# A change to a kernel

A Trainium2 kernel in Tile. Each change is traced through the code before it is run; then its result is given, and at the end why.

## The inputs

From the reference program:

~~~python
D_MODEL = 1024
BATCH = 1
SEQ = 256
DEPTH = 1
D_MIX = D_MODEL
D_LRU = D_MIX // 2
D_ATTN = D_MIX - D_LRU
N_LRU_BLOCKS = 8
LRU_BLOCK = D_LRU // N_LRU_BLOCKS
CONV_WIDTH = 4
LRU_C = 8.0
N_HEADS = 8
HEAD_DIM = D_ATTN // N_HEADS
MOBA_BLOCK = 256
MOBA_TOPK = 3
Q_CHUNK = 32
REL_BUCKETS = 32
REL_MAX_DIST = 128
N_GROUPS = 4
EXPERTS_PER_GROUP = 8
N_EXPERTS = N_GROUPS * EXPERTS_PER_GROUP
EXPERT_TOPK = 2
D_EXPERT = 256
MOE_ROWS = 128
LN_EPS = 1e-5
DEEPNORM_ALPHA = (2.0 * DEPTH) ** 0.25
DEEPNORM_BETA = (8.0 * DEPTH) ** -0.25
N_MOD = 6
D_IN_PROJ = 2 * D_LRU + 3 * D_ATTN
kernel_name = 'hymba_rglru_moba_hmoe_deepnorm_layer'
~~~

The reference program's inputs, by name, type and shape:

~~~text
x: float32 [1, 256, 1024]
c: float32 [1, 1024]
w_ada: float32 [1, 1024, 6144]
b_ada: float32 [1, 6144]
w_in: float32 [1, 1024, 2560]
conv_w: float32 [1, 4, 512]
conv_b: float32 [1, 512]
w_gate_a: float32 [1, 8, 64, 64]
b_gate_a: float32 [1, 8, 64]
w_gate_x: float32 [1, 8, 64, 64]
b_gate_x: float32 [1, 8, 64]
lru_lambda: float32 [1, 512]
rel_bias: float32 [32, 8]
norm_lru_g: float32 [1, 512]
norm_attn_g: float32 [1, 512]
w_out: float32 [1, 1024, 1024]
ln1_g: float32 [1, 1024]
ln1_b: float32 [1, 1024]
w_router_group: float32 [1, 1024, 4]
b_router_group: float32 [1, 4]
w_router_expert: float32 [1, 1024, 32]
b_router_expert: float32 [1, 32]
w1: float32 [1, 32, 1024, 256]
w3: float32 [1, 32, 1024, 256]
w2: float32 [1, 32, 256, 1024]
ln2_g: float32 [1, 1024]
ln2_b: float32 [1, 1024]
~~~

## The kernel

This version passes the check below. Parts that the changes do not touch are left out, as marked.

~~~python
import math
from contextlib import ExitStack
import numpy as np
import concourse.bass as bass
import concourse.tile as tile
from concourse import mybir
from concourse._compat import with_exitstack
F32 = mybir.dt.float32
F32R = mybir.dt.float32r
BF = mybir.dt.bfloat16
I32 = mybir.dt.int32
U32 = mybir.dt.uint32
AF = mybir.ActivationFunctionType
OP = mybir.AluOpType
AX = mybir.AxisListType
PSUM = bass.MemoryType.PSUM
DRAM = bass.MemoryType.DRAM
S, D = 256, 1024
H, DH = 8, 64
NE, DE = 32, 256
KD = D // 128
EPS = 1e-5
ALPHA = 2.0 ** 0.25
LRU_C = 8.0
NEG = -1e30
NB = 32
MAXD = 128
NS, RS = 4, 9
U128, U64, U32N = 7, 8, 8
UA, UB, UC = 1, 1 + U128, 1 + U128 + U64
NU = 1 + U128 + U64 + U32N
class Pack:
    def __init__(self):
        self.cols, self.at, self.n = [], {}, 0
    def put(self, name, a):
        a = np.asarray(a)
        b = np.zeros((128, a.shape[1]), np.float32)
        b[:a.shape[0]] = a
        self.at[name] = (self.n, a.shape[1])
        self.n += a.shape[1]
        self.cols.append(b)
    def array(self):
        return np.ascontiguousarray(np.concatenate(self.cols, 1))
def buckets():
    rel = np.arange(384) - 127
    n = np.maximum(rel, 0)
    half = NB // 2
    big = half + np.floor(np.log(np.maximum(n, 1) / half) / math.log(MAXD / half) * half + 1e-9).astype(int)
    bucket = np.where(n < half, n, np.minimum(big, NB - 1))
    oh = np.zeros((NB + 1, 384))
    oh[bucket, np.arange(384)] = rel >= 0
    oh[NB] = rel < 0
    return oh
def shape_constants(k):
    p = np.arange(128)
    e = np.arange(NE)
    k.put("before", (p[:, None] < p[None, :]).astype(np.float32))
    k.put("e", np.tile(e, (128, 1)))
    k.put("grp", np.tile(e // 8, (128, 1)))
    k.put("seg", np.tile(np.concatenate([(e > 0)] * 3), (128, 1)))
    k.put("p", p[:, None])
    k.put("p2", 2 * p[:, None] + np.arange(2)[None, :])
def pack_inputs(i):
# ... lines 64 to 68 left out
    a.put("iota", np.tile(p, (128, 1)))
    a.put("slot", p[:, None] + 128 * np.arange(NU)[None, :])
    a.put("ubase", np.tile(128 * np.arange(NU), (128, 1)))
    prior = np.stack([i["b_router_expert"][0], np.repeat(i["b_router_group"][0], NE // 4)])
    a.put("prow", np.tile(prior.reshape(1, -1), (128, 1)))
# ... lines 74 to 94 left out
PAR = {"cw": 0, "cb": 16, "ba": 20, "bx": 24, "lam": 28, "gl": 32, "ga": 36}
def arrays_of(inputs):
    i = {k: np.asarray(v) for k, v in inputs.items()}
    a, b, wg, rb, ln = pack_inputs(i)
    r = {k: np.ascontiguousarray(i[k]) for k in ("x", "w_ada", "w_in", "w_out", "w1", "w3", "w2")}
    r["b_ada"] = np.ascontiguousarray(i["b_ada"].reshape(12, 512))
    r["pack_a"], r["pack_b"], r["w_gate"], r["rb"], r["ln"] = a.array(), b.array(), wg, rb, ln
    return r, a.at, b.at
@with_exitstack
def layer(ctx: ExitStack, tc: tile.TileContext, at_a, at_b, x, w_ada, b_ada, w_in, w_out, w1, w3, w2,
          pack_a, pack_b, w_gate, rb, ln, out, dbg=None):
    nc = tc.nc
    te, ve, se, ge, sy = nc.tensor, nc.vector, nc.scalar, nc.gpsimd, nc.sync
    dbg = dbg or {}
    def dump(name, ap):
        if name in dbg:
            sy.dma_start(dbg[name], ap)
    cst = ctx.enter_context(tc.tile_pool(name="cst", bufs=1))
    drm = ctx.enter_context(tc.tile_pool(name="drm", bufs=1, space=DRAM))
    ctx.enter_context(tc.manual_schedule())
    psc = ctx.enter_context(ExitStack())
    psa = psc.enter_context(tc.tile_pool(name="psa", bufs=1, space=PSUM, reuse_waits="tile"))
    psp = psc.enter_context(tc.tile_pool(name="psp", bufs=3, space=PSUM, reuse_waits="tile"))
    psx_ = ctx.enter_context(ExitStack())
    psx = psx_.enter_context(tc.tile_pool(name="psx", bufs=4, space=PSUM, side="right", reuse_waits="tile"))
    chain = ctx.enter_context(ExitStack())
    tmp = chain.enter_context(tc.tile_pool(name="tmp", bufs=2, side="right", reuse_waits="tile"))
    ch = chain.enter_context(tc.tile_pool(name="ch", bufs=1, side="right", reuse_waits="tile"))
    mox = ctx.enter_context(tc.tile_pool(name="mox", bufs=1))
    front = ctx.enter_context(ExitStack())
    misc = front.enter_context(tc.tile_pool(name="mis", bufs=1, reuse_waits="tile")).tile([128, 4096], F32, name="misc")
    early = ctx.enter_context(ExitStack())
    split_pool = early.enter_context(tc.tile_pool(name="spl", bufs=1, reuse_waits="tile"))
    ul = split_pool.tile([128, 2, KD, 256], F32R, name="ul")
    arena = cst.tile([128, 28672], F32, name="arena")
    X = arena[:, 20480:28672]
    def slot(i):
        return arena[:, i * 4096:(i + 1) * 4096]
    def t4(i):
        return X[:, 4096 + i * 1024:4096 + (i + 1) * 1024].rearrange("p (a b) -> p a b", a=4)
    turn = [0]
    def bank(pool=None):
        turn[0] += 1
        return (pool or (psx, psp)[turn[0] % 2]).tile([128, 512], F32, name="b")
    def abank():
        return psa.tile([128, 512], F32, name="a")
    xt = ch.tile([128, 2, D], F32, name="xt")
    pka = cst.tile([128, pack_a.shape[1]], F32, name="pka")
    pkb = ch.tile([128, pack_b.shape[1]], F32, name="pkb")
    wgt = misc[:, 0:1024]
    brows = misc[:, 2048:3072].rearrange("p (g n) -> p g n", g=2)
    def A(name):
        o, w = at_a[name]
        return pka[:, o:o + w]
    def K(name, rows=128):
        o, w = at_b[name]
        return pkb[:rows, o:o + w]
    def P(name, m, n=1):
        o = at_a["par"][0] + PAR[name] + m
        return pka[:, o:o + n]
# ... lines 155 to 157 left out
    def load(s, src):
        n, w = src.shape[1:]
        t = (slot(s) if isinstance(s, int) else s).rearrange("p (k n) -> p k n", k=n)
        for h in range(2):
            q = slice(h * n // 2, (h + 1) * n // 2)
            sy.dma_start(t[:, q], src[:, q])
        return t
    def load_vec(v, q, s):
        return load(s, ada[:, 4 * q:4 * q + 4, v * D:(v + 1) * D])
    def load_ada(g, q, s):
        return load(s, ada[:, 2 * q:2 * q + 2, g * 2048:(g + 1) * 2048])
    def load_win(j, s):
        return load(s, win[:, :, j * 512:(j + 1) * 512])
    def load_wo(j, s):
        return load(s, wov[:, 4 * j:4 * j + 4])
    se.dma_start(pka, pack_a)
    rbt = misc[:NB + 1, 3072:3464]
    sy.dma_start(xt[:, 0], x[0, 0:128])
    se.dma_start(rbt, rb)
    sy.dma_start(xt[:, 1], x[0, 128:256])
    AD, W = {}, {}
    V1 = {}
# ... lines 180 to 185 left out
    negh = cst.tile([128, 2], F32, name="negh")
    ve.memset(negh, -0.5)
    ones32 = ch.tile([128, 32], F32, name="ones32")
    ve.memset(ones32, 1.0)
    avg = ch.tile([128, 1], F32, name="avg")
    ve.memset(avg, 1.0 / (32 * 512))
    inv32 = ch.tile([128, 1], F32, name="inv32")
    ve.memset(inv32, 1.0 / 32)
    onesf = ch.tile([128, 128], F32, name="onesf")
    ge.memset(onesf, 1.0)
    oneb = ch.tile([128, 128], BF, name="oneb")
    ge.memset(oneb, 1.0)
    def rstd_of(dst, var):
        ve.tensor_scalar(dst, var, EPS, None, op0=OP.add)
        ge.tensor_tensor(dst, dst, negh[:, :dst.shape[1]], op=OP.pow)
    def stats(src):
        st = tmp.tile([128, 2, 6], F32, name="bst")
        mv = tmp.tile([128, 2], F32, name="bmv", bufs=4)
        rs = tmp.tile([128, 1], F32, name="brs", bufs=4)
        for h in range(2):
            ve.bn_stats(st[:, h], src[h] if isinstance(src, (list, tuple)) else src[:, h * 512:(h + 1) * 512])
        ve.bn_aggr(mv, st)
        rstd_of(rs, mv[:, 1:2])
        return mv, rs
    sil = ch.tile([128, KD], F32, name="sil")
    se.activation(sil, A("c"), AF.Tanh, scale=0.5)
    ve.tensor_scalar(sil, sil, 0.5, 0.5, op0=OP.mult, op1=OP.add)
    ve.tensor_mul(sil, sil, A("c"))
    cd = ch.tile([128, KD, 32], F32, name="cd")
    ve.tensor_copy(cd, sil[:, :, None].to_broadcast([128, KD, 32]))
    sel4 = ident[:, 0:128:32]
    pv = bank(psp)
    te.matmul(pv[:H, :384], rbt[:, 384:392], rbt[:, 0:384], start=True, stop=True)
    vr = misc[:H, 2048:2432]
    nx = ch.tile([128, 2, D], F32, name="nx")
    nxT = [bank(psx) for _ in range(4)]
    for i in range(2):
        mv, rs = stats(xt[:, i])
# ... lines 224 to 228 left out
    for b in range(4):
        q = slice(2 * b, 2 * b + 2)
        n = nxT[b].rearrange("p (k t) -> p k t", k=2)
        se.activation(ul[:, 0, q], n, AF.Copy)
        ve.tensor_copy(nT[:, q], n)
        ve.tensor_sub(ul[:, 1, q], n, ul[:, 0, q])
    ve.tensor_copy(vr, pv[:H, :384])
    vrd = drm.tile([H, 384], F32, name="vrd")
    se.dma_start(vrd, vr)
    T = X[:, 0:2048].rearrange("p (h j) -> p h j", h=H)
    hb = ch.tile([128, 8], F32, name="hb")
    ge.tensor_scalar(hb, P("ba", 0, 8), 0.5, None, op0=OP.mult)
    sp = ch.tile([128, 6, 4], F32, name="sp")
# ... lines 242 to 244 left out
    ve.tensor_tensor(a_, a_, lam, op=OP.max)
    se.activation(w_, a_, AF.Exp, scale=-1.0)
    ge.tensor_scalar(s_, w_, 2.0, None, op0=OP.add)
# ... lines 248 to 256 left out
    ge.tensor_scalar(acc_, acc_, 2.0, None, op0=OP.mult)
    ge.tensor_add(r_, r_, acc_)
    cs = ch.tile([128, 2, 4], F32, name="cs")
    ge.tensor_scalar(cs[:, 0], r_, -0.5 * LRU_C, None, op0=OP.mult)
    ge.tensor_scalar(cs[:, 1], r_, 0.5 * LRU_C, None, op0=OP.mult)
    def vec_cols(v):
        pa = abank()
        for k in range(KD):
            for j in range(4):
                te.matmul(pa[32 * j:32 * j + 32, 0:256], cd[:, k], V1[v, k // 4][:, k % 4, j * 256:(j + 1) * 256],
                          start=(k == 0), stop=(k == KD - 1), skip_group_check=True, tile_position=(0, 32 * j))
        r = tmp.tile([128, 256], F32, name="row", bufs=1)
        ve.tensor_copy(r, pa[:, 0:256])
        p = bank(psp if v else psx)
        for s in range(2):
            te.matmul(p[:, s:8:2], r[:, s * 128:(s + 1) * 128], sel4, start=True, stop=True)
        return p[:, 0:8]
    mod1 = ch.tile([128, 2, 8], F32, name="mod1")
# ... lines 275 to 277 left out
    def rows_of(w, scale=None):
        units.extend((w, k, scale) for k in range(KD))
    def ahead(n):
        while len(split) < min(n, len(units)):
            w, k, scale = units[len(split)]
            t = split_pool.tile([128, 2, 512], F32R, name="w", bufs=4)
            if scale is None:
                se.activation(t[:, 0], w[:, k], AF.Copy)
                ve.tensor_sub(t[:, 1], w[:, k], t[:, 0])
            else:
                se.activation(t[:, 0], w[:, k], AF.Copy, scale=scale[:, k:k + 1])
                ve.scalar_tensor_tensor(t[:, 1], w[:, k], scale[:, k:k + 1], t[:, 0], op0=OP.mult, op1=OP.subtract)
            split.append(t)
    def half(bs, m):
        return bs[m // 2][:, (m % 2) * 256:(m % 2) * 256 + 256]
    parts3 = ((0, 0), (0, 1), (1, 0))
    def proj_T(u, pool, after=None):
        bs = [bank(pool) for _ in range(2)]
        for k in range(KD):
            ahead(u + k + 4)
            t = split[u + k]
            for m in range(4):
                for a, b in parts3:
                    te.matmul(half(bs, m), t[:, a, m * 128:(m + 1) * 128], ul[:, b, k], start=(k + m % 2 + a + b == 0),
                              stop=(k == KD - 1 and a == 1), skip_group_check=True)
            if after:
                after(k)
        return bs
    rows_of(W["x"], mod1[:, 1])
    px = proj_T(0, psp)
    W["y"] = load_win(1, 0)
    sy.dma_start(pkb, pack_b)
    rows_of(W["y"])
    p = vec_cols(0)
    ahead(9)
    W["q"] = load_win(2, 3)
    sy.dma_start(wgt, w_gate)
    ge.memset(brows[:, 0], 0.0)
    sy.dma_start(brows[0:128:32, 0], b_ada[4:8])
    AD[1, 0] = load_ada(1, 0, 1)
    ve.tensor_add(mod1[:, 0], p, A("bcol")[:, 0:8])
    shd = misc[:, 3072:3328].rearrange("p (k n) -> p k n", k=KD)
    ve.tensor_copy(shd, mod1[:, 0, :, None].to_broadcast([128, KD, 32]))
    def u_part(k):
        se.activation(ul[:, 0, k], nT[:, k], AF.Identity, scale=mod1[:, 1, k:k + 1], bias=mod1[:, 0, k:k + 1])
        (ge if k % 2 else ve).tensor_scalar(nT[:, k], nT[:, k], mod1[:, 1, k:k + 1], mod1[:, 0, k:k + 1], op0=OP.mult,
                                            op1=OP.add)
        ve.tensor_sub(ul[:, 1, k], nT[:, k], ul[:, 0, k])
    u_part(0)
    u_part(1)
    pb = bank(psx)
    for k in range(KD):
        j = k % 4
        te.matmul(pb[32 * j:32 * j + 32], shd[:, k], W["x"][:, k], start=(k < 4), stop=(k >= 4), skip_group_check=True,
                  tile_position=(0, 32 * j))
    W["k"] = load_win(3, 2)
    sy.dma_start(T, bass.AP(tensor=vrd.tensor, offset=vrd.offset, ap=[[1, 128], [384, H], [1, 256]]))
    AD[1, 1] = load_ada(1, 1, 4)
    rowx = brows[:, 1]
    xb = ch.tile([128, 4], F32, name="xb")
    xl, xc = t4(0), t4(1)
    def shift(m):
        se.activation(xl[:, m], half(px, m), AF.Identity, bias=xb[:, m:m + 1])
    def conv(m):
        se.activation(xc[:, m], xl[:, m], AF.Identity, scale=P("cw", 12 + m), bias=P("cb", m))
        for j in range(1, 4):
            ve.scalar_tensor_tensor(xc[:, m, j:], xl[:, m, :S - j], P("cw", (3 - j) * 4 + m), xc[:, m, j:],
                                    op0=OP.mult, op1=OP.add)
    def after_y(k):
        if k < 6:
            u_part(k + 2)
        if k == 0:
            se.activation(rowx, pb, AF.Copy)
        elif k == 2:
            pb2 = bank(psp)
            for j in range(4):
                te.matmul(pb2[:, j:j + 1], rowx[:, j * 128:(j + 1) * 128], inv32, start=True, stop=True)
# ... lines 355 to 360 left out
    py = proj_T(8, psx, after_y)
# ... lines 362 to 365 left out
    trib = ch.tile([128, 128], BF, name="trib")
    ge.tensor_copy(trib, K("before"))
    prior = misc[:, 1792:1857]
    over = misc[:NE, 3456:3520].rearrange("p (a b) -> p a b", a=2)
    def compare_priors():
        row, col = prior[:, :NE], prior[:NE, 2 * NE:]
        ve.tensor_add(row, A("prow")[:, :NE], A("prow")[:, NE:])
        ve.tensor_add(col, A("pcol")[:NE, 0:1], A("pcol")[:NE, 1:2])
        ve.tensor_scalar(over[:, 0], row[:NE], col, None, op0=OP.is_lt)
        ve.scalar_tensor_tensor(over[:, 1], row[:NE], col, K("before")[:NE, :NE], op0=OP.is_equal, op1=OP.mult)
        ve.tensor_add(over[:, 0], over[:, 0], over[:, 1])
    def rank_priors():
        p = bank(psx)
        te.matmul(p[:, :NE], onesf[:NE], over[:, 0], start=True, stop=True)
        ve.tensor_copy(prior[:, NE:2 * NE], p[:, :NE])
    def early_experts():
        row, rank = prior[:, :NE], prior[:, NE:2 * NE]
        ve.tensor_scalar(stat, rank, RS - 0.5, 32.0, op0=OP.is_gt, op1=OP.mult)
        ve.scalar_tensor_tensor(stat, rank, RS + NS - 0.5, stat, op0=OP.is_lt, op1=OP.mult)
        ve.tensor_scalar(e32, rank, 32.0, -32.0 * RS, op0=OP.mult, op1=OP.add)
        eid = ch.tile([128, NS], F32, name="eid")
        for j in range(NS):
            ve.scalar_tensor_tensor(row, rank, float(RS + j), K("e"), op0=OP.is_equal, op1=OP.mult, accum_out=eid[:, j:j + 1])
        ve.tensor_scalar(eos, eid, 128.0, None, op0=OP.mult)
    stat = ch.tile([128, NE], F32, name="stat")
    e32 = ch.tile([128, NE], F32, name="e32")
    eos = ch.tile([128, NS], I32, name="eos")
    def ada_mm(g, q, pt):
        for k in range(2):
            for j in range(4):
                te.matmul(pt[32 * j:32 * j + 32], cd[:, 2 * q + k], AD[g, q][:, k, j * 512:(j + 1) * 512],
                          start=(q == 0 and k == 0), stop=(q == 3 and k == 1), skip_group_check=True, tile_position=(0, 32 * j))
    def ada_rows(pt):
        r = misc[:, 1024:1536]
        ve.tensor_add(r, pt, brows[:, 0])
        return r
    def vec_mm(v, q, pt):
        o = (v - 4) * 256
        for k in range(4):
            for j in range(4):
                te.matmul(pt[32 * j:32 * j + 32, o:o + 256], cd[:, 4 * q + k], V1[v, q][:, k, j * 256:(j + 1) * 256],
                          start=(q + k == 0), stop=(q == 1 and k == 3), skip_group_check=True, tile_position=(0, 32 * j))
    def vec_rows(v, pt):
        o = (v - 4) * 256
        r = misc[:, 1536:1792] if v == 4 else tmp.tile([128, 256], F32, name="row", bufs=1)
        ve.tensor_add(r, pt[:, o:o + 256], brows[:, 1, o:o + 256])
        return r
    wg = wgt.rearrange("p (m g j) -> p m g j", m=4, g=2)
    tha, thx = t4(2), t4(3)
    av, tv = t4(0), tha
    a2 = t4(1)
    hs = t4(1)
    def after_q(k):
        if k == 0:
            conv(3)
        elif k == 1:
            compare_priors()
        elif k == 3:
            pg = [[], []]
            for m in range(4):
                for g in range(2):
                    if m % 2 == 0:
                        pg[g].append(bank(psx))
                    te.matmul(half(pg[g], m), wg[:, m, g], xc[:, m], start=True, stop=True)
            for m in range(4):
                se.activation(tha[:, m], half(pg[0], m), AF.Tanh, scale=0.5, bias=hb[:, m:m + 1])
                se.activation(thx[:, m], half(pg[1], m), AF.Tanh, scale=0.5, bias=hb[:, 4 + m:5 + m])
        elif k == 5:
            exps(0)
# ... lines 435 to 441 left out
    def exps(m):
        se.activation(av[:, m], tha[:, m], AF.Exp, scale=cs[:, 0, m:m + 1], bias=cs[:, 0, m:m + 1])
    def tanhs(m):
        se.activation(tv[:, m], tha[:, m], AF.Tanh, scale=cs[:, 1, m:m + 1], bias=cs[:, 1, m:m + 1])
    def after_k(k):
        if k == 0:
            ve.tensor_mul(a2, av, av)
            tanhs(0)
        elif k == 1:
            tanhs(1)
            tanhs(2)
        elif k == 2:
            tanhs(3)
            ve.scalar_tensor_tensor(a2, a2, 1.0, tv, op0=OP.add, op1=OP.mult)
        elif k == 3:
            se.activation(a2, a2, AF.Sqrt, scale=0.25)
        elif k == 4:
            ve.tensor_mul(thx, thx, a2)
        elif k == 5:
            for m in range(4):
                ve.tensor_tensor_scan(hs[:, m], av[:, m], thx[:, m], 0.0, op0=OP.mult, op1=OP.add)
        elif k == 7:
            ve.tensor_mul(hs, hs, gy)
    qT = nx[:, 0].rearrange("p (m t) -> p m t", m=4)
    kT = nx[:, 1].rearrange("p (m t) -> p m t", m=4)
    pa1 = abank()
    ada_mm(1, 0, pa1)
    AD[1, 2] = load_ada(1, 2, 1)
    rows_of(W["k"])
    pq = proj_T(16, psp, after_q)
    AD[1, 3] = load_ada(1, 3, 3)
    qh = [qT[:, 2 * b:2 * b + 2].rearrange("p a b -> p (a b)") for b in range(2)]
    se.activation(qh[0], pq[0], AF.Copy, scale=DH ** -0.5)
    ve.tensor_scalar(qh[1], pq[1], DH ** -0.5, None, op0=OP.mult)
    ada_mm(1, 1, pa1)
    V1[4, 0] = load_vec(4, 0, 4)
    rows_of(W["v"])
    ge.memset(brows[:, 1], 0.0)
    sy.dma_start(brows[0:128:32, 1].rearrange("p (v n) -> p v n", v=2),
                 b_ada[8:12].rearrange("(v a) (h n) -> (a h) v n", v=2, h=2))
    pk = proj_T(24, psp, after_k)
    wo = [load_wo(0, 2)]
    ada_mm(1, 2, pa1)
    ada_mm(1, 3, pa1)
    wo.append(load_wo(1, 1))
    V1[4, 1] = load_vec(4, 1, 3)
    for b in range(2):
        se.activation(kT[:, 2 * b:2 * b + 2], pk[b].rearrange("p (a b) -> p a b", a=2)[:, :, ::-1], AF.Copy)
    rows1 = ada_rows(pa1)
    sqt = t4(0)
    AT = {}
    def heads(i, b):
        return [4 * (b // 2) + b % 2 + 2 * c for c in range(2)] if i else [b + 2 * c for c in range(4)]
    def scores(i, b, pool=None):
        n, w = (2, 256) if i else (4, 128)
        p = bank(pool)
        q3 = p.rearrange("p (a b) -> p a b", a=n)
        hh = heads(i, b)
        for c, h in enumerate(hh):
            m, r = h // 2, (h % 2) * 64
            te.matmul(q3[:, c], qT[r:r + 64, m, i * 128:(i + 1) * 128], kT[r:r + 64, m, 256 - w:256], start=True, stop=True)
        s = tmp.tile([128, 512], F32, name="s")
        z = tmp.tile([128, 12], F32, name="z")
        s3 = s.rearrange("p (a b) -> p a b", a=n)
        AT[i, b] = s3, z
        ve.tensor_tensor(s3, q3, T[:, hh[0]:hh[-1] + 1:2, 0:w], op=OP.add)
        ve.tensor_reduce(z[:, 0:n], s3, axis=AX.X, op=OP.max, negate=True)
        for c in range(n):
            se.activation(s3[:, c], s3[:, c], AF.Exp, bias=z[:, c:c + 1], accum_out=z[:, 4 + c:5 + c])
    turns = [0]
    def norm(i, b):
        s3, z = AT[i, b]
        n, w = s3.shape[1:]
        ve.reciprocal(z[:, 8:8 + n], z[:, 4:4 + n])
        at = turns[0] % 2 * 512
        turns[0] += 1
        sn = misc[:, at:at + 512].rearrange("p (a b) -> p a b", a=n)
        ve.tensor_tensor(sn, s3[:, :, ::-1], z[:, 8:8 + n, None].to_broadcast([128, n, w]), op=OP.mult)
        AT[i, b] = sn, at
    def pt(i, b):
        sn, at = AT[i, b]
        n, w = sn.shape[1:]
        p = bank()
        for c in range(n):
            for j in range(w // 128):
                o = (j * n + c) * 128
                te.transpose(p[:, o:o + 128], sn[:, c, j * 128:(j + 1) * 128], ident)
        t = misc[:, 3072 + at:3584 + at]
        se.activation(t, p, AF.Copy)
        AT[i, b] = t
    def pv_mm(i, g):
        n = 2 if i else 4
        p = bank()
        for c in range(n):
            for j in range(4 // n):
                for s in range(2):
                    h = heads(i, 2 * g + s)[c]
                    te.matmul(p[s * 64:s * 64 + 64, c * 128:c * 128 + 128], V[:, j, h * 64:(h + 1) * 64],
                              AT[i, 2 * g + s][:, (j * n + c) * 128:(j * n + c) * 128 + 128], start=(j == 0),
                              stop=(j == 4 // n - 1), skip_group_check=True, tile_position=(0, 64 * s))
        m0, o = 2 * g, i * 128
        q = p[:, 0:n * 128].rearrange("p (m t) -> p m t", m=n)
        se.activation(sqa[:, m0:m0 + n, o:o + 128], q, AF.Square)
        for m in range(n):
            ve.tensor_scalar(mT[:, 4 + m0 + m, o:o + 128], q[:, m], P("ga", m0 + m), None, op0=OP.mult)
    V = X[:, 2048:3072].rearrange("p (i d) -> p i d", i=2)
    sqa = t4(3)
    pvv = [bank(psp) for _ in range(2)]
    def v_part(k):
        ahead(32 + k + 4)
        t = split[32 + k]
        for i in range(2):
            for wa, ua in parts3:
                te.matmul(pvv[i], ul[:, ua, k, i * 128:(i + 1) * 128], t[:, wa], start=(k + wa + ua == 0),
                          stop=(k == KD - 1 and wa == 1))
    def rms_rows(sq, pool=None):
        w = sq.shape[2]
        p = bank(pool)
        for m in range(4):
            te.matmul(p[32 * m:32 * m + 32, :w], ones32, sq[:, m], start=True, stop=True, skip_group_check=True,
                      tile_position=(0, 32 * m))
        row = tmp.tile([128, 256], F32, name="row", bufs=1)[:, :w]
        se.activation(row, p[:, :w], AF.Copy)
        return row
    def rms_cols(row, r, pool=None):
        n = r.shape[1]
        p2 = bank(pool)
        for i in range(n):
            te.matmul(p2[:, i:i + 1], row[:, i * 128:(i + 1) * 128], avg, start=True, stop=True)
        rstd_of(r, p2[:, :n])
    def wo_mm(i, h, part, pool=None):
        p = bank(pool)
        for m in range(4):
            k = 4 * part + m
            te.matmul(p, mT[:, k, i * 128:(i + 1) * 128], wo[k // 4][:, k % 4, h * 512:(h + 1) * 512],
                      start=(m == 0), stop=(m == 3))
        return p
    def base(i, h):
        p = wo_mm(i, h, 0)
        sl = slice(h * 512, (h + 1) * 512)
        ve.scalar_tensor_tensor(xt[:, i, sl], p, rl[:, i:i + 1], xt[:, i, sl], op0=OP.mult, op1=OP.add)
    mod2p = mox.tile([128, 2, 8], F32, name="mod2p")
    def mod2_cols(o, rows, lo, n):
        p = bank(psp)
        w = 128 // n
        for h in range(n):
            for k in range(KD):
                te.matmul(p[w * h:w * h + w, k:k + 1], rows[:, k::KD], sel4[:, lo + h:lo + h + 1],
                          start=True, stop=True, skip_group_check=True, tile_position=(0, w * h))
        se.activation(mod2p[:, o], p[:, 0:8], AF.Copy, bias=float(o))
    g1b = X[:, 3072:4096]
    for h in range(2):
        ge.partition_broadcast(g1b[:, h * 512:(h + 1) * 512], rows1[32 * h:32 * h + 1])
    for k in range(4):
        ge.tensor_mul(wo[0][:, k], wo[0][:, k], g1b)
    rl = ch.tile([128, 2], F32, name="rl")
    ra = ch.tile([128, 2], F32, name="ra")
    v_part(0)
    mod2_cols(0, rows1, 2, 2)
    se.activation(sqt, hs, AF.Square)
    v_part(1)
    scores(0, 0, psx)
    v_part(2)
    v_part(3)
    row = rms_rows(sqt, psx)
    ahead(40)
    scores(0, 1, psx)
    norm(0, 0)
    v_part(4)
    V1[5, 0] = load_vec(5, 0, 0)
    rms_cols(row, rl, psx)
    for k in range(5, KD):
        v_part(k)
    for i in range(2):
        se.activation(V[:, i], pvv[i], AF.Copy)
    early.close()
    late = ctx.enter_context(tc.tile_pool(name="lat", bufs=1, reuse_waits="tile"))
    last = late.tile([128, 4096], F32, name="last")
    V1[5, 1] = load_vec(5, 1, last)
    merge = ctx.enter_context(ExitStack())
    merge_pool = merge.enter_context(tc.tile_pool(name="mrg", bufs=1, reuse_waits="tile"))
    mT = merge_pool.tile([128, 8, 256], F32, name="mT")
    lnb = merge_pool.tile([128, 2, D], F32, name="lnb")
    for k in range(4):
        ge.tensor_mul(wo[1][:, k], wo[1][:, k], g1b)
    for i in range(2):
        se.activation(xt[:, i], xt[:, i], AF.Copy, scale=ALPHA)
    for m in range(4):
        ve.tensor_scalar(mT[:, m], hs[:, m], P("gl", m), None, op0=OP.mult)
    lnr = t4(2).rearrange("p a b -> p (a b)")
    sy.dma_start(lnr[0:33:32], ln[0:2])
    pa2 = abank()
    ex = {"w1": w1[0].rearrange("e (p k) f -> (e p) (k f)", k=KD), "w3": w3[0].rearrange("e (p k) f -> (e p) (k f)", k=KD),
          "w2": w2[0].rearrange("e (p k) f -> (e p) (k f)", k=2)}
    srows = []
    def load_static(e, part):
        if not srows:
            srows.extend(nc.values_load(eos[0:1, j:j + 1], engines=[mybir.EngineType.SP], min_val=0, max_val=(NE - 1) * 128)
                         for j in range(NS))
        src = ex[("w1", "w3", "w2")[part]][bass.ds(srows[e], 128)]
        sy.dma_start(place[e][1] if part == 2 else place[e][0][:, part * 2048:(part + 1) * 2048], src)
    w2_at = [arena[:, o:o + 2048] for o in (8192, 10240, 4096, 6144, 24576, 26624)]
    place = [(slot(4), w2_at[0]), (slot(3), w2_at[1]), (slot(0), w2_at[2]), (last, w2_at[3])]
    def statics(*parts):
        for e, part in parts:
            load_static(e, part)
# ... lines 648 to 650 left out
    lg = ch.tile([128, 2, 40], F32, name="lg")
    ve.memset(lg, NEG)
    crow = ch.tile([128, 144], F32, name="crow")
    aid = ch.tile([128, 128], F32, name="aid")
    ve.tensor_scalar(aid, ident, ALPHA, None, op0=OP.mult)
    def bn(i, src):
        st = tmp.tile([128, 2, 6], F32, name="bst")
        mv = tmp.tile([128, 2], F32, name="bmv", bufs=4)
        for h in range(2):
            ve.bn_stats(st[:, h], src[:, h * 512:(h + 1) * 512])
        return st, mv
    def bn_end(st, mv):
        rs = tmp.tile([128, 1], F32, name="brs", bufs=4)
        ve.bn_aggr(mv, st)
        rstd_of(rs, mv[:, 1:2])
        return mv, rs
    def z_of(i, bs):
        st = tmp.tile([128, 2, 6], F32, name="bst")
        mv = tmp.tile([128, 2], F32, name="bmv", bufs=4)
        for h in range(2):
            sl = slice(h * 512, (h + 1) * 512)
            ve.scalar_tensor_tensor(xt[:, i, sl], bs[h], ra[:, i:i + 1], xt[:, i, sl], op0=OP.mult, op1=OP.add)
            ve.bn_stats(st[:, h], xt[:, i, sl])
        return bn_end(st, mv)
    def x2_of(i, mv, rs):
        for h in range(2):
            sl = slice(h * 512, (h + 1) * 512)
            ve.scalar_tensor_tensor(xt[:, i, sl], xt[:, i, sl], mv[:, 0:1], lnb[:, 0, sl], op0=OP.subtract, op1=OP.mult)
        for h in range(2):
            sl = slice(h * 512, (h + 1) * 512)
            ve.scalar_tensor_tensor(xt[:, i, sl], xt[:, i, sl], rs, lnb[:, 1, sl], op0=OP.mult, op1=OP.add)
    def raw_T(i):
        zT = t4(3 * i).rearrange("p a b -> p (a b)").rearrange("p (k t) -> p k t", k=KD)
        for b in range(2):
            p = bank(psp)
            for k in range(4):
                te.transpose(p[:, k * 128:(k + 1) * 128], xt[:, i, 4 * b + k::KD], ident)
            se.activation(zT[:, 4 * b:4 * b + 4], p.rearrange("p (a t) -> p a t", a=4), AF.Copy)
        return zT
    def raw_mm(i, zT):
        p = bank(psp)
        for k in range(KD):
            te.matmul(p[:, 0:36], zT[:, k], wsh[:, k, 0:36], start=(k == 0), stop=(k == KD - 1))
        return p
    def raw_end(i, p, st):
        mv, rs = st
        t = tmp.tile([128, 36], F32, name="lgr")
        ve.scalar_tensor_tensor(t, crow[:, 0:36], mv[:, 0:1], p[:, :36], op0=OP.mult, op1=OP.add)
        ve.scalar_tensor_tensor(t, t, rs, crow[:, 72:108], op0=OP.mult, op1=OP.add)
        return t
    def logits(i, t, st):
        mv, rs = st
        ve.scalar_tensor_tensor(t, crow[:, 36:72], mv[:, 0:1], t, op0=OP.mult, op1=OP.add)
        ve.scalar_tensor_tensor(lg[:, i, 0:36], t, rs, crow[:, 108:144], op0=OP.mult, op1=OP.add)
    def cols_of(v):
        return v[:, :, None].to_broadcast([128, KD, 36])
    wsd = ch.tile([128, KD, 36], F32, name="wsd")
    wsum = ch.tile([128, 144], F32, name="wsum")
    def constants():
        ve.tensor_tensor(wsh[:, :, 36:72], wr, cols_of(mod2p[:, 1]), op=OP.mult)
        ve.tensor_tensor(wsh[:, :, 0:36], wsh[:, :, 36:72], cols_of(A("lcol")[:, 0:8]), op=OP.mult)
        ve.tensor_tensor(wsh[:, :, 72:108], wsh[:, :, 36:72], cols_of(A("lcol")[:, 8:16]), op=OP.mult)
        ve.tensor_reduce(wsum[:, 0:108], wsh.rearrange("p k e -> p e k"), axis=AX.X, op=OP.add)
    def constants_mm():
        p = abank()
        te.matmul(p[:, 0:108], onesf, wsum[:, 0:108], start=True, stop=True)
        se.activation(crow[:, 0:72], p[:, 0:72], AF.Copy, scale=-1.0)
        se.activation(crow[:, 72:108], p[:, 72:108], AF.Copy)
    def constants_shift():
        ve.tensor_tensor(wsd, wr, cols_of(mod2p[:, 0]), op=OP.mult)
        ve.tensor_reduce(wsum[:, 108:144], wsd.rearrange("p k e -> p e k"), axis=AX.X, op=OP.add)
    def constants_shift_mm():
        p = bank(psp)
        te.matmul(p[:, 0:36], onesf, wsum[:, 108:144], start=True, stop=False)
        te.matmul(p[:, 0:36], onesf[0:1], K("br", 1), start=False, stop=True)
        se.activation(crow[:, 108:144], p[:, 0:36], AF.Copy)
    norm(0, 1)
    pt(0, 0)
    early_experts()
    vec_mm(4, 0, pa2)
    statics((0, 0), (0, 1))
    pt(0, 1)
    scores(1, 0)
    constants_shift()
    pv_mm(0, 0)
    scores(1, 1)
    norm(1, 0)
    base(0, 0)
    row = rms_rows(sqa[:, :, 0:128])
    vec_mm(4, 1, pa2)
    statics((1, 0), (1, 1))
    pt(1, 0)
    rms_cols(row, ra[:, 0:1])
    norm(1, 1)
    base(0, 1)
    pt(1, 1)
    scores(1, 2, psp)
    bs = [wo_mm(0, h, 1, psx) for h in range(2)]
    lnst = [z_of(0, bs)]
    norm(1, 2)
    scores(1, 3, psp)
    vec_mm(5, 0, pa2)
    statics((2, 0), (2, 1))
    pv_mm(1, 0)
    pt(1, 2)
    norm(1, 3)
    rows2 = vec_rows(4, pa2)
    for i in range(2):
        ge.partition_broadcast(lnb[:, i], lnr[32 * i:32 * i + 1])
    base(1, 0)
    zT0 = raw_T(0)
    x2_of(0, *lnst[0])
    pt(1, 3)
    vec_mm(5, 1, pa2)
    statics((3, 0), (3, 1))
    mod2_cols(1, rows2, 0, 4)
    constants_shift_mm()
    pv_mm(1, 1)
    base(1, 1)
    statics((0, 2), (1, 2))
    constants()
    row = rms_rows(sqa[:, :, 128:256], psp)
    bs = [wo_mm(1, 0, 1, psx)]
    rms_cols(row, ra[:, 1:2], psp)
    st0 = bn_end(*bn(0, x2[:, 0]))
    rows3 = vec_rows(5, pa2)
    bs.append(wo_mm(1, 1, 1, psx))
    statics((2, 2), (3, 2))
    constants_mm()
    pl0 = raw_mm(0, zT0)
    lnst.append(z_of(1, bs))
    place += [(misc, w2_at[4]), (X[:, 0:4096], w2_at[5])]
    nmr = ch.tile([128, 2], F32, name="nmr")
    def parts(i, mv, rs):
        ge.tensor_scalar(nmr[:, i:i + 1], mv[:, 0:1], rs, -1.0, op0=OP.mult, op1=OP.mult)
        se.activation(n2[:, i], x2[:, i], AF.Identity, scale=rs, bias=nmr[:, i:i + 1])
        se.activation(nhl[:, 0, i], n2[:, i], AF.Copy)
    def low_part(i):
        ge.tensor_sub(nhl[:, 1, i], n2[:, i], nhl[:, 0, i])
    psx_.close()
    accp = ctx.enter_context(tc.tile_pool(name="accp", bufs=1, space=PSUM, side="right", reuse_waits="tile"))
    acc = [[accp.tile([128, 512], F32, name=f"acc{i}{h}") for h in range(2)] for i in range(2)]
    def acc_init(i, h):
        te.matmul(acc[i][h], aid, x2[:, i, h * 512:(h + 1) * 512], start=True, stop=False, skip_group_check=True)
    g2b = mox.tile([128, D], F32, name="g2b")
    for j in range(4):
        ge.partition_broadcast(g2b[:, j * 256:(j + 1) * 256], rows3[32 * j:32 * j + 1])
    zT1 = raw_T(1)
    t0 = raw_end(0, pl0, lnst[0])
    logits(0, t0, st0)
    pl1 = raw_mm(1, zT1)
    x2_of(1, *lnst[1])
    st1 = bn(1, x2[:, 1])
    t1 = raw_end(1, pl1, lnst[1])
    merge.close()
    nhl = ctx.enter_context(tc.tile_pool(name="nhp", bufs=1, reuse_waits="tile")).tile([128, 2, 2, D], F32R, name="nhl")
    st1 = bn_end(*st1)
    parts(0, *st0)
    parts(1, *st1)
    low_part(0)
    low_part(1)
    sm = ch.tile([128, 2, 8], F32, name="sm")
    em = ch.tile([128, 2, 8], F32, name="em")
    gi = ch.tile([128, 2, 8], U32, name="gi")
    ei = ch.tile([128, 2, 8], U32, name="ei")
    mk = ch.tile([128, 2, NE], F32, name="mk")
    om = ch.tile([128, 2, 2, NE], F32, name="om")
    mb = ch.tile([128, 2, NE], BF, name="mb")
    def top(i):
        ve.max(sm[:, i], lg[:, i, NE:40])
        ve.max_index(gi[:, i], sm[:, i], lg[:, i, NE:40])
        ve.tensor_scalar(mk[:, i], K("grp"), gi[:, i, 0:1], NEG, op0=OP.not_equal, op1=OP.mult)
        ve.tensor_add(mk[:, i], mk[:, i], lg[:, i, :NE])
        ve.max(em[:, i], mk[:, i])
        ve.max_index(ei[:, i], em[:, i], mk[:, i])
        for k in range(2):
            ve.tensor_scalar(om[:, k, i], K("e"), ei[:, i, k:k + 1], None, op0=OP.is_equal)
        ve.tensor_add(mb[:, i], om[:, 0, i], om[:, 1, i])
# ... lines 829 to 831 left out
    dump("lg", lg)
    p = bank(psp)
    te.matmul(p[:, 64:96], oneb, mb[:, 0], start=True, stop=False)
    te.matmul(p[:, 64:96], oneb, mb[:, 1], start=False, stop=True)
# ... lines 836 to 838 left out
    ns = ch.tile([128, NE], F32, name="ns")
    r = ch.tile([128, NE], F32, name="r")
    blk = ch.tile([128, 3, NE], F32, name="blk")
    inc = ch.tile([128, 3, NE], F32, name="inc")
    ve.tensor_sub(ns, p[:, 64:96], stat)
    ve.tensor_scalar(r, ns, 192.0, None, op0=OP.is_gt)
# ... lines 845 to 850 left out
    un = ch.tile([128, 2], F32, name="un")
# ... lines 852 to 859 left out
    eidc = ch.tile([128, 4], F32, name="eidc")
    jnk = ch.tile([128, NE], F32, name="jnk")
# ... lines 862 to 864 left out
    gw = ch.tile([128, 2, 2], F32, name="gw")
    gt = ch.tile([128, 2, 8], F32, name="gt")
    gs = ch.tile([128, 4, 2], F32, name="gs")
    ve.tensor_scalar(gs[:, 0], sm[:, :, 0], -1.0, None, op0=OP.mult)
    ve.tensor_sub(gs[:, 2], em[:, :, 1], em[:, :, 0])
    for i in range(2):
        se.activation(gt[:, i], lg[:, i, NE:40], AF.Exp, bias=gs[:, 0, i:i + 1], accum_out=gs[:, 1, i:i + 1])
    se.activation(gs[:, 2], gs[:, 2], AF.Exp)
    warm = ch.tile([128, 1], F32, name="warm")
    se.activation(warm, ones32[:, 0:1], AF.Silu)
    nui = mox.tile([128, 4], I32, name="nui")
    ve.tensor_copy(nui[:, 0:3], inc[:, :, NE - 1])
    ve.tensor_copy(nui[:, 3:4], un[:, 1:2])
    p2 = bank(psp)
    for a in range(3):
        te.transpose(p2[:, a * 128:(a + 1) * 128], eidc[:, a:a + 1].to_broadcast([128, 128]), ident)
    rk = ch.tile([128, 2, NE], F32, name="rk")
    ve.tensor_copy(rk, p[:, 0:64].rearrange("p (i e) -> p i e", i=2))
    exc = ch.tile([128, 3, NE], F32, name="exc")
    pl = ch.tile([128, 6, NE], F32, name="pl")
# ... lines 885 to 887 left out
    eoi = mox.tile([128, 3, 40], I32, name="eoi")
    ve.tensor_scalar(eoi, p2[:, :384].rearrange("p (a b) -> p a b", a=3)[:, :, :40], 128.0, K("p"), op0=OP.mult,
                     op1=OP.add)
    eo2 = mox.tile([128, 2, 40], I32, name="eo2")
    w2r = w2[0].rearrange("e f d -> (e f) d")
    pool_n, sync_n = {}, {}
    def count(a, m):
        for to, eng in ((pool_n, mybir.EngineType.Pool), (sync_n, mybir.EngineType.SP)):
            to[a] = nc.values_load(nui[0:1, a:a + 1], engines=[eng], min_val=0, max_val=m)
    def fetch(a, ks, at, what="132", sync=False, have=False):
        n = sync_n if sync else pool_n
        def one(k, to, name):
            if sync:
                row = nc.values_load(eoi[0:1, a, k:k + 1], engines=[mybir.EngineType.SP], min_val=0, max_val=(NE - 1) * 128)
                sy.dma_start(to, ex[name][bass.ds(row, 128)])
            else:
                at = eoi[:, a, k:k + 1] if name in ex else eo2[:, name, k:k + 1]
                ge.indirect_dma_start(out=to, out_offset=None, in_=ex.get(name, w2r),
                                      in_offset=bass.IndirectOffsetOnAxis(ap=at, axis=0),
                                      bounds_check=NE * (128 if name in ex else 256) - 1, oob_is_err=False)
        for part, name, lo in (("13", "w1", 0), ("13", "w3", 2048), ("2", "w2", 0), ("h", "w2", 0), ("h", "w2", 1024)):
            if part in what:
                for k, i in zip(ks, at):
                    to = place[i][part != "13"][:, lo:lo + (1024 if part == "h" else 2048)]
                    name = lo // 1024 if part == "h" else name
                    if a == 2 and k < 4:
                        with tc.If(n[3] < k + 1) as c:
# ... lines 915 to 937 left out
    for i in range(2):
        for h in range(2):
            acc_init(i, h)
    p_ = bank(psp)
    for k in range(2):
        for i in range(2):
            j = 2 * k + i
            te.transpose(p_[:, j * 128:(j + 1) * 128], gw[:, k, i:i + 1].to_broadcast([128, 128]), ident)
    ve.scalar_tensor_tensor(base_a, exc[:, 0], 128.0, stat, op0=OP.mult, op1=OP.subtract)
    ve.tensor_scalar(q1, exc[:, 1], 64.0, float(128 * UB), op0=OP.mult, op1=OP.add)
    ve.tensor_scalar(base_b, exc[:, 2], 32.0, float(128 * UC), op0=OP.mult, op1=OP.add)
    ve.tensor_scalar(base_a, base_a, float(128 * UA), None, op0=OP.add)
    ve.tensor_mul(q1, q1, blk[:, 1])
    ve.tensor_mul(base_b, base_b, blk[:, 2])
# ... lines 952 to 955 left out
    s2 = ch.tile([128, 2, NE], F32, name="s2")
    cmp_ = ch.tile([128, 2, 2, NE], F32, name="cmp")
    def bc(a):
        return a[:, None, :].to_broadcast([128, 2, NE])
# ... lines 960 to 966 left out
    sl4 = ch.tile([128, 2, 2], F32, name="sl4")
    for k in range(2):
        ve.tensor_mul(om[:, k], om[:, k], s2)
    ve.tensor_reduce(sl4, om, axis=AX.X, op=OP.add)
    sla = mox.tile([128, NU, 4], F32, name="sla")
# ... lines 972 to 976 left out
    oh = mox.tile([128, 2, 256], F32R, name="oh")
    def gather(us, x):
# ... lines 979 to 984 left out
        def run():
            for b in range(4):
# ... lines 987 to 992 left out
                for k in (2 * b, 2 * b + 1):
                    q = p[:, (k % 2) * 256:(k % 2) * 256 + n]
                    sc, sh = mod2p[:, 1, k:k + 1], mod2p[:, 0, k:k + 1]
                    if k % 2:
                        se.activation(xg[x][:, k, :n], q, AF.Identity, scale=sc, bias=sh)
                    else:
                        ve.tensor_scalar(xg[x][:, k, :n], q, sc, sh, op0=OP.mult, op1=OP.add)
        return run
    first = gather([0, UA], 0)
    p = bank(psp)
    for k in range(2):
        for i in range(2):
# ... lines 1005 to 1007 left out
    mo = ctx.enter_context(tc.tile_pool(name="mo", bufs=1, side="right", reuse_waits="tile"))
    xg = [mo.tile([128, KD, 256], F32, name="xg0")]
    srow = mo.tile([128, 512], F32, name="srow")
    wrow = mo.tile([128, 512], F32, name="wrow")
    se.activation(srow, p, AF.Copy)
    se.activation(wrow, p_, AF.Copy)
    psc.close()
    lnr = mo.tile([128, 512], F32, name="lnr")
    for i in range(2):
        sy.dma_start(lnr[64 * i:64 * i + 33:32], ln[2 + i:3 + i].rearrange("a (h n) -> (a h) n", h=2))
    pms = [ctx.enter_context(tc.tile_pool(name=f"pm{b}", bufs=1, space=PSUM, reuse_waits="tile")) for b in range(4)]
    ring = [0, 1, 2, 3]
    xg.append(mo.tile([128, KD, 256], F32, name="xg1"))
    kept = [None]
    def mbank():
        b = next(b for b in ring if b != kept[0])
        ring.remove(b)
        ring.append(b)
        return pms[b].tile([128, 512], F32, name="m")
    G = mo.tile([128, 256], F32R, name="G")
    yh = mo.tile([128, D], F32R, name="yh")
    yl = mo.tile([128, D], F32R, name="yl")
    hh = mo.tile([128, 256], F32, name="hh")
    hT = mo.tile([128, 2, 128], F32, name="hT")
    def combine(h):
        sl = slice(h * 512, (h + 1) * 512)
        for y in (yh, yl):
            for i in range(2):
                te.matmul(acc[i][h], G[:, i * 128:(i + 1) * 128], y[:, sl], start=False, stop=False, skip_group_check=True)
    def unit(u, ng, at, x, c, then=None, before=True):
        w = 128 // ng
        xs = xg[x][:, :, c * 128:(c + 1) * 128]
        col = A("slot")[:, u:u + 1]
        junk = mo.tile([128, 512], F32, name="ys", bufs=2)
        ws = mo.tile([128, 1], F32, name="ws", bufs=2)
        ve.scalar_tensor_tensor(junk, srow, col, wrow, op0=OP.is_equal, op1=OP.mult, accum_out=ws)
        run = gather(*then) if then else None
        ph = mbank()
        for a in range(2):
            for k in range(KD):
                for g in range(ng):
                    te.matmul(ph[g * w:(g + 1) * w, a * 256:(a + 1) * 256], xs[:, k, g * w:(g + 1) * w],
                              place[at[g]][0].rearrange("p (a k f) -> p a k f", a=2, k=KD)[:, a, k], start=(k == 0),
                              stop=(k == KD - 1), skip_group_check=True, tile_position=(0, g * w))
        se.activation(hh, ph[:, 0:256], AF.Silu)
        ve.tensor_mul(hh, hh, ph[:, 256:512])
# ... lines 1054 to 1058 left out
        for j in range(2):
            te.transpose(p[:, j * 128:(j + 1) * 128], hh[:, j::2], ident)
        se.activation(hT.rearrange("p a b -> p (a b)"), p[:, :256], AF.Copy)
        if before:
            combine(1)
# ... lines 1064 to 1066 left out
        for j, h in ((0, 0), (0, 1), (1, 0), (1, 1)) if ng == 4 else ((0, 0), (1, 0), (0, 1), (1, 1)):
            for g in range(ng):
                te.matmul(ps[h][g * w:(g + 1) * w], hT[:, j, g * w:(g + 1) * w],
                          place[at[g]][1][:, j * 1024 + h * 512:j * 1024 + (h + 1) * 512], start=(j == 0), stop=(j == 1),
                          skip_group_check=True, tile_position=(0, g * w))
        for h, p in enumerate(ps):
            ys = mo.tile([128, 512], F32, name="ys", bufs=2)
            q = 512 >> h
            for o in range(0, 512, q):
                sl = slice(h * 512 + o, h * 512 + o + q)
                ve.scalar_tensor_tensor(ys[:, o:o + q], p[:, o:o + q], ws, g2b[:, sl], op0=OP.mult, op1=OP.mult)
                se.activation(yh[:, sl], ys[:, o:o + q], AF.Copy)
            for o in range(0, 512, q):
                sl = slice(h * 512 + o, h * 512 + o + q)
                ve.tensor_sub(yl[:, sl], ys[:, o:o + q], yh[:, sl])
    n128, n64, n32 = [nc.values_load(nui[0:1, i:i + 1], min_val=0, max_val=m) for i, m in ((0, U128), (1, 2 * U64), (2, NE))]
    def region(n, step, j, end, one, final=None):
        if j < end:
            with tc.If(n > step * j) as c:
                one(j)
                region(n, step, j + 1, end, one, final)
            if final:
                with c.Else():
                    final()
        elif final:
            final()
    def keep():
        kept[0] = ring[0]
    def use():
        ring.remove(kept[0])
        ring.insert(0, kept[0])
        kept[0] = None
    first()
    def once(a, n, f):
        with tc.If(sync_n[a] < n):
            f()
    def first_of_b():
        fetch(1, [5], [5], "132", True)
    def first_of_c(at, what="132", sync=True):
        fetch(2, at, at, what, sync)
# ... lines 1107 to 1109 left out
    fetch(1, [2, 3], [2, 3])
    once(1, 3, lambda: first_of_c([2, 3]))
    unit(UA, 1, [4], 0, 1, ([UA + 1, UA + 2], 0))
    fetch(1, [4], [4])
    def one128(j):
        if j > 1:
            fetch(0, [j], [5], "132", True)
        then = ([v for v in (UA + j + 1, UA + j + 2) if v < UB], 0) if j % 2 == 0 and j + 1 < U128 else None
        unit(UA + j, 1, [5], 0, 1 - j % 2, then)
        once(0, j + 2, first_of_b)
    keep()
    region(n128, 1, 1, U128, one128)
    use()
    once(1, 5, lambda: first_of_c([4, 5]))
    unit(UB, 2, [0, 1], 1, 0, ([UB + 2, UC], 0))
    first_of_c([0, 1], sync=False)
    def one64(j):
        if j > 2:
            fetch(1, [2 * j, 2 * j + 1], [4, 5], "132", True)
        then = ([v for v in (UB + j + 1, UB + j + 2) if v < UC], 1) if j % 2 == 0 and j + 1 < U64 else None
        x, c = {1: (1, 1), 2: (0, 0)}.get(j, (1, 1 - j % 2))
        unit(UB + j, 2, [2, 3] if j == 1 else [4, 5], x, c, then)
        if j == 1:
            first_of_c([2, 3], sync=False)
        else:
            once(1, 2 * j + 3, lambda: first_of_c([4, 5]))
    keep()
    region(n64, 2, 1, U64, one64)
    use()
    lnb2 = xg[1].rearrange("p k t -> p (k t)").rearrange("p (i d) -> p i d", i=2)
    for j in range(4):
        ge.partition_broadcast(lnb2[:, j // 2, j % 2 * 512:j % 2 * 512 + 512], lnr[32 * j:32 * j + 1])
    def pos(k):
        return [q % 6 for q in k]
# ... lines 1144 to 1157 left out
    one32(0)
    region(n32, 4, 1, U32N, one32, lambda: [combine(h) for h in range(2)])
    ot = arena[:, 2 * D:4 * D].rearrange("p (i d) -> p i d", i=2)
    tmp = mo
    ms = [stats([acc[i][0], acc[i][1]]) for i in range(2)]
    nm = mo.tile([128, 1], F32, name="nm")
    ge.tensor_scalar(nm, ms[1][0][:, 0:1], ms[1][1], -1.0, op0=OP.mult, op1=OP.mult)
    for i, h in ((1, 1), (0, 0), (0, 1), (1, 0)):
# ... lines 1166 to 1168 left out
        if i + h == 2:
            se.activation(o, acc[i][h], AF.Identity, scale=rs, bias=nm)
            ge.tensor_mul(o, o, lnb2[:, 0, sl])
            ge.tensor_add(o, o, lnb2[:, 1, sl])
        else:
            ve.scalar_tensor_tensor(o, acc[i][h], mv[:, 0:1], lnb2[:, 0, sl], op0=OP.subtract, op1=OP.mult)
            ve.scalar_tensor_tensor(o, o, rs, lnb2[:, 1, sl], op0=OP.mult, op1=OP.add)
            sy.dma_start(out[0, i * 128:(i + 1) * 128, sl], o)
    sy.dma_start(out[0, 128:256, 512:D], ot[:, 1, 512:D])
def kernel(**inputs):
    import concourse.bacc as bacc
    from concourse.bass_utils import run_bass_kernel_spmd
    nc = bacc.Bacc("TRN2", target_bir_lowering=False, num_devices=1)
    arrays, at_a, at_b = arrays_of(inputs)
    args = {n: nc.dram_tensor(f"in_{n}", a.shape, mybir.dt.from_np(a.dtype), kind="ExternalInput").ap()
            for n, a in arrays.items()}
    o = nc.dram_tensor("out", (1, S, D), F32, kind="ExternalOutput").ap()
    with tile.TileContext(nc) as tc:
        layer(tc, at_a, at_b, out=o, **args)
    r = run_bass_kernel_spmd(nc, [{f"in_{n}": a for n, a in arrays.items()}], core_ids=[0])
    return r.results[0]["out"]
~~~

## The check

Each version is built for the chip and then run in the instruction-level simulator with its race detector on. The run must end, and the outputs must be finite and agree with the reference within bounds. A version can fail by a data race, a semaphore race, a deadlock, NaN or inf, wrong values, a read of memory that it has not written, or a refusal by the build. The simulator fills memory that was never written with NaN and refuses most reads of bytes that still belong to an earlier tile. Tile gives a tile its slot at its first write; tiles of one tag take their slots in the order in which the code first writes them, while other ready work may be reordered; a deadlock over slots is found when the kernel is built.

## Change 1, to the kernel above

~~~diff
--- before.py
+++ after.py
@@ -408,7 +408,7 @@
     def vec_rows(v, pt):
         o = (v - 4) * 256
         r = misc[:, 1536:1792] if v == 4 else tmp.tile([128, 256], F32, name="row", bufs=1)
-        ve.tensor_add(r, pt[:, o:o + 256], brows[:, 1, o:o + 256])
+        ve.scalar_tensor_tensor(r, pt[:, o:o + 256], 5.0 - v, brows[:, 1, o:o + 256], op0=OP.add, op1=OP.add)
         return r
     wg = wgt.rearrange("p (m g j) -> p m g j", m=4, g=2)
     tha, thx = t4(2), t4(3)
@@ -462,6 +462,10 @@
                 ve.tensor_tensor_scan(hs[:, m], av[:, m], thx[:, m], 0.0, op0=OP.mult, op1=OP.add)
         elif k == 7:
             ve.tensor_mul(hs, hs, gy)
+    def mod2_cols(o, rows):
+        t = drm.tile(list(rows.shape), F32, name=f"mod2d{o}")
+        sy.dma_start(t, rows)
+        return lambda e: e.dma_start(mod2p[:, o], t.rearrange("a n -> (a n)").rearrange("(p k) -> p k", k=KD))
     qT = nx[:, 0].rearrange("p (m t) -> p m t", m=4)
     kT = nx[:, 1].rearrange("p (m t) -> p m t", m=4)
     pa1 = abank()
@@ -488,6 +492,8 @@
     for b in range(2):
         se.activation(kT[:, 2 * b:2 * b + 2], pk[b].rearrange("p (a b) -> p a b", a=2)[:, :, ::-1], AF.Copy)
     rows1 = ada_rows(pa1)
+    mod2p = mox.tile([128, 2, 8], F32, name="mod2p")
+    mod2_cols(0, rows1[64:128:32])(sy)
     sqt = t4(0)
     AT = {}
     def heads(i, b):
@@ -580,15 +586,6 @@
         p = wo_mm(i, h, 0)
         sl = slice(h * 512, (h + 1) * 512)
         ve.scalar_tensor_tensor(xt[:, i, sl], p, rl[:, i:i + 1], xt[:, i, sl], op0=OP.mult, op1=OP.add)
-    mod2p = mox.tile([128, 2, 8], F32, name="mod2p")
-    def mod2_cols(o, rows, lo, n):
-        p = bank(psp)
-        w = 128 // n
-        for h in range(n):
-            for k in range(KD):
-                te.matmul(p[w * h:w * h + w, k:k + 1], rows[:, k::KD], sel4[:, lo + h:lo + h + 1],
-                          start=True, stop=True, skip_group_check=True, tile_position=(0, w * h))
-        se.activation(mod2p[:, o], p[:, 0:8], AF.Copy, bias=float(o))
     g1b = X[:, 3072:4096]
     for h in range(2):
         ge.partition_broadcast(g1b[:, h * 512:(h + 1) * 512], rows1[32 * h:32 * h + 1])
@@ -597,7 +594,6 @@
     rl = ch.tile([128, 2], F32, name="rl")
     ra = ch.tile([128, 2], F32, name="ra")
     v_part(0)
-    mod2_cols(0, rows1, 2, 2)
     se.activation(sqt, hs, AF.Square)
     v_part(1)
     scores(0, 0, psx)
@@ -731,13 +727,14 @@
     statics((0, 0), (0, 1))
     pt(0, 1)
     scores(1, 0)
-    constants_shift()
     pv_mm(0, 0)
     scores(1, 1)
     norm(1, 0)
     base(0, 0)
     row = rms_rows(sqa[:, :, 0:128])
     vec_mm(4, 1, pa2)
+    rows2 = vec_rows(4, pa2)
+    read2 = mod2_cols(1, rows2[0:128:32])
     statics((1, 0), (1, 1))
     pt(1, 0)
     rms_cols(row, ra[:, 0:1])
@@ -751,19 +748,17 @@
     scores(1, 3, psp)
     vec_mm(5, 0, pa2)
     statics((2, 0), (2, 1))
+    read2(sy)
     pv_mm(1, 0)
     pt(1, 2)
     norm(1, 3)
-    rows2 = vec_rows(4, pa2)
+    constants_shift()
     for i in range(2):
         ge.partition_broadcast(lnb[:, i], lnr[32 * i:32 * i + 1])
     base(1, 0)
     zT0 = raw_T(0)
     x2_of(0, *lnst[0])
     pt(1, 3)
-    vec_mm(5, 1, pa2)
-    statics((3, 0), (3, 1))
-    mod2_cols(1, rows2, 0, 4)
     constants_shift_mm()
     pv_mm(1, 1)
     base(1, 1)
@@ -773,7 +768,6 @@
     bs = [wo_mm(1, 0, 1, psx)]
     rms_cols(row, ra[:, 1:2], psp)
     st0 = bn_end(*bn(0, x2[:, 0]))
-    rows3 = vec_rows(5, pa2)
     bs.append(wo_mm(1, 1, 1, psx))
     statics((2, 2), (3, 2))
     constants_mm()
@@ -792,18 +786,21 @@
     acc = [[accp.tile([128, 512], F32, name=f"acc{i}{h}") for h in range(2)] for i in range(2)]
     def acc_init(i, h):
         te.matmul(acc[i][h], aid, x2[:, i, h * 512:(h + 1) * 512], start=True, stop=False, skip_group_check=True)
-    g2b = mox.tile([128, D], F32, name="g2b")
-    for j in range(4):
-        ge.partition_broadcast(g2b[:, j * 256:(j + 1) * 256], rows3[32 * j:32 * j + 1])
     zT1 = raw_T(1)
     t0 = raw_end(0, pl0, lnst[0])
     logits(0, t0, st0)
     pl1 = raw_mm(1, zT1)
+    vec_mm(5, 1, pa2)
+    statics((3, 0), (3, 1))
+    rows3 = vec_rows(5, pa2)
     x2_of(1, *lnst[1])
     st1 = bn(1, x2[:, 1])
     t1 = raw_end(1, pl1, lnst[1])
     merge.close()
     nhl = ctx.enter_context(tc.tile_pool(name="nhp", bufs=1, reuse_waits="tile")).tile([128, 2, 2, D], F32R, name="nhl")
+    g2b = mox.tile([128, D], F32, name="g2b")
+    for j in range(4):
+        ge.partition_broadcast(g2b[:, j * 256:(j + 1) * 256], rows3[32 * j:32 * j + 1])
     st1 = bn_end(*st1)
     parts(0, *st0)
     parts(1, *st1)
~~~

### Trace

1. The diff, in order.
- `vec_rows`: `tensor_add` becomes `scalar_tensor_tensor` with immediate `5.0 - v`; reads `pa2` (PSUM) and `brows[:, 1]`, writes `misc[:, 1536:1792]` or tag "row".
- New `mod2_cols(o, rows)`: DRAM tiles `mod2d0`/`mod2d1`, one DMA out, one DMA back into `mod2p[:, o]`.
- `mod2p` is allocated earlier, and column set 0 is loaded right after `rows1`.
- The old matmul `mod2_cols` and its call after `v_part(0)` are removed (one psp bank).
- `constants_shift()` moves later; `rows2` and the DMA of `mod2d1` move to after `vec_mm(4, 1, pa2)`; `read2(sy)` follows `statics((2, 0), (2, 1))`.
- `vec_mm(5, 1, pa2)`, `statics((3, 0), (3, 1))` and `rows3` move from before `constants_mm()` to after `pl1 = raw_mm(1, zT1)`; the old `mod2_cols(1, ...)` goes.
- `g2b` and its broadcasts move below the `nhl` pool.

2. Does the new `vec_rows` compute the same numbers? The old `mod2_cols` added `bias=float(o)`, 1.0 for o=1 and 0.0 for o=0. Now v=4 adds 5.0-4=1.0 in `rows2`, and v=5 adds 0.0 in `rows3`. `rows1` comes from the unchanged `ada_rows` and gets nothing, matching o=0. Operands: one tensor from PSUM, one from SBUF, an immediate, output in SBUF. The Trainium skill's PSUM page allows VectorE at most one PSUM tensor input, which this respects. The values agree.

3. Does the DRAM round trip keep the layout? `rows1[64:128:32]` is partitions 64 and 96, shape [2, 512]. Flat index f = 512h + n, read back as partition f // 8, column f % 8. The old matmul put `rows[32 * (lo + h), 8m+k]` at partition 64h+m, column k: 8(64h+m)+k = 512h+8m+k, the same. For `rows2[0:128:32]`, shape [4, 256]: 256h+8m+k = 8(32h+m)+k, the same. The two DRAM tiles have different names, hence different tags in `drm`. The read goes through the tile `t`, so Tile sees it depend on the write; the semaphore wait covers what queue order alone would not. Layout and order hold.

4. Who writes `mod2p` before it is read? `[:, 0]` is written by the DMA following `rows1`, well before `constants_shift()`. `[:, 1]` is written by `read2(sy)`, which precedes `constants()` and `gather`'s printed uses. Could SP stall on `rows2`? That needs `vec_mm(4, 1)`, whose inputs were loaded by earlier SP DMAs (`V1[4, 1]` into slot 3), and `brows[:, 1]`, also loaded earlier. No cycle there.

5. The `pa2` bank contents. `vec_mm(4, q)` writes columns 0:256 and `vec_mm(5, q)` columns 256:512 of one bank. `start=(q + k == 0)` in `vec_mm(5, 0)` clears bits across the bank, but the v=4 group is complete at q=1,k=3 before it. `rows2` now reads between the two groups, a tracked same-bank access. No value is lost.

6. Removed psp banks flip `turn[0] % 2` between the two old calls. Among the holders in that span, `bs` takes two psx banks out of 4, and each `scores`, `pt` and `pv_mm` bank is consumed by its own following reads. After the second removal the parity is back. With psp=3, `pl0` plus two `raw_T(1)` banks fit. This closes.

7. Buffers behind the delayed `vec_mm(5, 1)`: `V1[5, 1]` sits in `last`, which `statics((3, 0), (3, 1))` overwrites. The statics call still comes after the matmuls in code, so the write waits on them. `statics((2, 2), (3, 2))` writes w2_at[2] (4096:6144) and w2_at[3] (6144:8192), not `last`. Tag "row" (bufs=1): the last `rms_rows` row is read in `rms_cols` before `rows3` is first written. Both are in order.

8. Who else takes a slot from `psa`? The pool is `tc.tile_pool(name="psa", bufs=1, space=PSUM, reuse_waits="tile")` and `abank` returns `psa.tile([128, 512], F32, name="a")`: one tag, one slot. Callers: `vec_cols`, `pa1`, `pa2`, and `constants_mm`, whose first line is `p = abank()`.
- Before the change: `vec_mm(5, 1, pa2)`, `rows3 = vec_rows(5, pa2)`, then `constants_mm()`. `pa2` had its last read before the next tile's first write.
- After: first writes are `pa2` at `vec_mm(4, 0, pa2)`, then `constants_mm`'s `p` at `te.matmul(p[:, 0:108], onesf, wsum[:, 0:108], ...)`. Yet `pa2` is still accessed by `vec_mm(5, 1, pa2)` (16 matmuls) and by `rows3`, both later in code.

9. Can that matmul get the slot? Tile's release of `pa2` depends on all its accessors, `rows3` included. `rows3` needs the 16 matmuls of `vec_mm(5, 1)`. These are on TensorE, behind `constants_mm`'s matmul and `raw_mm(0)`, `raw_T(1)`, `raw_mm(1)`. The kernel enters `tc.manual_schedule()`, so the written order is taken as each engine's order. TensorE thus stands at the `constants_mm` matmul waiting for a release that needs TensorE itself to go on: a cycle.

10. Could the scheduler break it by hoisting `vec_mm(5, 1)` and `rows3`? Their data (`cd`, `V1[5, 1]`, `brows`) do not depend on `crow`, so a free scheduler might. Under the manual schedule the hoist is not available as the name and code read; the Trainium skill does not say. There is a second chain too: `rows3` stands on VectorE behind `t0 = raw_end(0, ...)`, which reads `crow[:, 0:36]` written from `p`. In written order VectorE blocks as well.

11. `g2b` after the `nhl` pool: `mox` already gives out `nui`, `eoi` and `oh` later still, and `g2b` is first read in `unit`, later. `rows3` in `tmp` has no intervening "row" tile. No additional failure follows.

12. Weighing: arithmetic, layout, DRAM ordering and SBUF reuse all close. The single-slot tag "a" does not: the next tile is first written while `pa2` still has accesses ahead on the same in-order engine. In written order this is certain and would be met while building, before any value is computed. The forecast is a slot deadlock; the remaining doubt is whether the builder reorders around it.

Verdict before the run: it deadlocks (chance of passing: 6 in 100).

### Result

The version deadlocked.

~~~text
DeadlockException: Deadlock detected!
Tile a_1472 (needed by I-1473, InstMatmult from kernel.py::712) is waiting for a slot of tag 'a' (without tag= or offset=, a tile's tag is its name) of pool 'psa' (bufs=1); all of that tag's slots are held by a_1121.
If the tiles on a line above must be live at the same time, raise bufs= for their tag or give some of them another tag.
  line 1183, in kernel: with tile.TileContext(nc) as tc:
~~~

## Trying a fix

Steps 8 and 9 found this fault. Tag 'a' of pool 'psa' has one slot: a_1121 is `pa2`, and a_1472 is the bank that I-1473, the matmul in `constants_mm`, writes first. Giving that product a `psp` bank keeps `vec_mm(5, 1, pa2)` and `rows3` where the change put them.

~~~diff
--- before.py
+++ after.py
@@ -709,5 +709,5 @@
         ve.tensor_reduce(wsum[:, 0:108], wsh.rearrange("p k e -> p e k"), axis=AX.X, op=OP.add)
     def constants_mm():
-        p = abank()
+        p = bank(psp)
         te.matmul(p[:, 0:108], onesf, wsum[:, 0:108], start=True, stop=True)
         se.activation(crow[:, 0:72], p[:, 0:72], AF.Copy, scale=-1.0)
~~~

After the patch no new tile of tag 'a' is first written while `pa2` lives. In `psp`, `p`, `pl0` and the first bank of `raw_T(1)` fill three slots; the second bank takes that of `p`, whose two activations stand earlier on ScalarE. The extra turn of `turn[0]` meets no later printed `bank()` without a pool. The remaining risk is a fault of the moved DMAs that the deadlock hid. Chance of passing: 88 in 100.

The patched version passed the check.

The run confirms that a `psp` bank for `constants_mm` removes the slot cycle and that the moved DMAs, `rows3` and `g2b` pass with it; the patched version was not run on a chip. The patch cures the fault for the check and keeps the whole change. It gives up one free turn of the three `psp` slots, which that product now shares with `pl0` and `raw_T(1)`. The run does not show which slot each tile took.

## Why change 1 failed

The rule comes from the code and the message: with one slot, a tag's next tile cannot be first written until the holder's last access is done, so that access may not stand behind the write on an in-order engine. Before the change, the last matmuls of `pa2` and `rows3` stood before `constants_mm()`, which protected its `abank()`.

On a chip. The build stops while the instructions are being ordered, so no program exists and nothing reaches a chip.

The trace in hindsight. Steps 8 and 9 decided it, and they hold. The numbers of step 2 stand. Step 10 left open whether the builder would hoist the later matmuls; the result settles that it did not. The layout and ordering findings of steps 3 to 5 and 7 fit the patched version, which keeps those lines and passed.

To carry over. When a change moves a pool tile's last accesses later, in PSUM or SBUF, list every other tile of the same tag first written in between and compare with `bufs`; with `bufs=1` under a manual schedule, one such tile closes a cycle when the accesses still to come stand behind its first write on an in-order engine.
